# A change to a kernel

A Trainium2 kernel in Tile. Each change is traced through the code before it is run; then its result is given, and at the end why.

## The inputs

From the reference program:

~~~python
D_MODEL = 1024
BATCH = 1
SEQ = 1024
DEPTH = 1
HEAD_DIM = 64
A_Q_HEADS = 8
A_KV_HEADS = 2
A_GROUP = A_Q_HEADS // A_KV_HEADS
A_WINDOW = 128
B_HEADS = 8
B_BRANCHES = ((128, 1), (512, 4), (2048, 16))
ROT_DIM = HEAD_DIM // 4
ROPE_THETA = 500000.0
D_FF = 4 * D_MODEL
A_Q_W = A_Q_HEADS * HEAD_DIM
A_KV_W = A_KV_HEADS * HEAD_DIM
B_W = B_HEADS * HEAD_DIM
MIX_W = A_Q_W + B_W
IN_W = A_Q_W + 2 * A_KV_W + 3 * B_W
N_MOD = 6
BLOCK = 128
EPS = 1e-6
NEG_INF = -1e30
kernel_name = 'hybrid_swa_sink_dilated_sqrelu_block'
_drawn_inputs = setup_inputs
def setup_inputs(seed: int = 0) -> dict:
    key = jax.random.key(seed)
    ks = jax.random.split(key, 17)
    f32 = jnp.float32
    def gain(k, n):
        return 1.0 + 0.05 * jax.random.normal(k, (DEPTH, n), f32)
    x = jax.random.normal(ks[0], (BATCH, SEQ, D_MODEL), f32)
    c = jax.random.normal(ks[1], (BATCH, D_MODEL), f32)
    offsets = jax.random.randint(ks[2], (BATCH, 1), 0, 1024, dtype=jnp.int32)
    positions = offsets + jnp.arange(SEQ, dtype=jnp.int32)[None, :]
    w_ada = jax.random.normal(ks[3], (DEPTH, D_MODEL, N_MOD * D_MODEL), f32) * D_MODEL ** -0.5
    b_ada = 0.02 * jax.random.normal(ks[4], (DEPTH, N_MOD * D_MODEL), f32)
    g_attn_pre = gain(ks[5], D_MODEL)
    g_attn_post = gain(ks[6], D_MODEL)
    w_in = jax.random.normal(ks[7], (DEPTH, D_MODEL, IN_W), f32) * D_MODEL ** -0.5
    sink_a = jax.random.normal(ks[8], (DEPTH, A_Q_HEADS), f32)
    g_mix_a = gain(ks[9], A_Q_W)
    g_mix_b = gain(ks[10], B_W)
    w_out = jax.random.normal(ks[11], (DEPTH, MIX_W, D_MODEL), f32) * MIX_W ** -0.5
    g_mlp_pre = gain(ks[12], D_MODEL)
    g_mlp_post = gain(ks[13], D_MODEL)
    w_up = jax.random.normal(ks[14], (DEPTH, D_MODEL, D_FF), f32) * D_MODEL ** -0.5
    w_down = jax.random.normal(ks[15], (DEPTH, D_FF, D_MODEL), f32) * D_FF ** -0.5
    return {'x': x, 'c': c, 'positions': positions, 'w_ada': w_ada, 'b_ada': b_ada,
            'g_attn_pre': g_attn_pre, 'g_attn_post': g_attn_post, 'w_in': w_in,
            'sink_a': sink_a, 'g_mix_a': g_mix_a, 'g_mix_b': g_mix_b, 'w_out': w_out,
            'g_mlp_pre': g_mlp_pre, 'g_mlp_post': g_mlp_post, 'w_up': w_up, 'w_down': w_down}
def setup_inputs(seed=0):
    import zlib
    import numpy as np
    out = dict(_drawn_inputs(seed))
    spreads = {}
    factors = {'sink_a': 8.0, 'g_mix_a': 2.867, 'g_mix_b': 3.076}
    for name, (base, spread) in spreads.items():
        noise = np.random.default_rng([zlib.crc32(name.encode()), seed]).standard_normal(out[name].shape)
        drawn = base * np.exp(spread * noise) if base else spread * noise
        out[name] = __import__('jax').numpy.asarray(drawn.astype(out[name].dtype))
    for name, factor in factors.items():
        out[name] = (out[name] * factor).astype(out[name].dtype)
    return out
~~~

## The kernel

This version passes the check below. Parts that the changes do not touch are left out, as marked.

~~~python
from contextlib import ExitStack
from functools import partial
import numpy as np
import concourse.bass as bass
import concourse.tile as tile
from concourse import mybir
from concourse._compat import with_exitstack
F32 = mybir.dt.float32
F32R = mybir.dt.float32r
I32 = mybir.dt.int32
BF16 = mybir.dt.bfloat16
AF = mybir.ActivationFunctionType
# ... lines 13 to 15 left out
P = 128
D = 1024
S = 1024
KC = D // P
TB = S // P
# ... lines 21 to 26 left out
def _split_const(value, top, bits, count):
    parts, rest, unit = [], value, 2.0 ** (top - bits)
    for _ in range(count):
        q = np.floor(rest / unit) * unit
        parts.append(float(q))
        rest -= q
        unit /= 2.0 ** bits
    return parts
# ... lines 35 to 53 left out
PARTS_B = (((0, 64, 2, "q", 0, 2), (1, 64, 2, "k", 0, 2)), ((0, 64, 2, "q", 1, 2), (1, 64, 2, "k", 1, 2)), ())
PARTS_A = (((0, 64, 2, "q", 0, 4), (1, 64, 2, "k", 0, 1)), ((0, 128, 1, "q", 1, 2),), ((0, 64, 1, "q", 2, 4),))
FIRST_B = [*range(0, 8), *range(16, 24), *range(8, 16), *range(24, 32)]
ROWS_B = [FIRST_B[r // 2] if r % 2 == 0 else 32 + r // 2 for r in range(64)]
ROWS_A = [r // 4 if r % 4 == 0 else 16 + 3 * (r // 4) + r % 4 - 1 for r in range(64)]
def _columns():
    out = []
    for u in range(6):
        if u > 1:
            q = [512 + 128 * u + 64 * h for h in range(2)]
            k, v = [x + 512 for x in q], [x + 1024 for x in q]
            parts, rows = PARTS_B, ROWS_B
        else:
            g = u
            q, k, v = [256 * g + 64 * h for h in range(4)], [512 + 64 * g], [640 + 64 * g]
            parts, rows = PARTS_A, ROWS_A
        for c in range(3):
            got = [h + d for h in v for d in range(64)] if c == 2 else []
            got = [0] * (P - len(got)) + got
            for p, n, step, whose, row, ds in parts[c]:
# ... lines 74 to 77 left out
def _host(inputs):
# ... lines 79 to 92 left out
    h["positions"] = np.ascontiguousarray(inputs["positions"][0].reshape(TB, P).T)
# ... lines 94 to 137 left out
class Sched:
# ... lines 139 to 149 left out
        o.dur, o.emit, o.deps, o.takes, o.gives = dur, emit, deps, takes, gives
        o.prio, o.after, o.kind, o.ev, o.gone = prio, after, kind, Ev(), False
# ... lines 152 to 154 left out
    def op(self, eng, dur, emit, deps=(), **kw):
        o = self.step(dur, emit, deps, **kw)
        o.alts = None
        if isinstance(eng, str):
            self.queue[eng].append(o)
        else:
            o.alts = dict(zip(eng, zip(dur, emit)))
            for e in eng:
                self.queue[e].append(o)
        return o.ev
# ... lines 165 to 186 left out
    def give_out(self, e, o, start):
# ... lines 188 to 192 left out
        end = start + dur
        if e == "SP":
            self.clk[e] = start + 0.62 * o.n
            self.dma = max(self.dma, start + 1.1) + max(dur, 0.62 * (o.n - 1))
            end = self.dma + 0.8
        else:
            self.clk[e] = end
        o.ev.t = end
        o.ev.eng = e
        o.gone = True
        for r, n in o.gives:
            r.give(end, n, e)
        self.end = end
# ... lines 206 to 281 left out
def t_dv(n):
    return 0.066 + 0.00104 * n
# ... lines 284 to 290 left out
AP_DV = 0.066
@with_exitstack
def hybrid_block(ctx: ExitStack, tc: tile.TileContext, x, positions, w_mod, w_ada, b_ada, g_attn_post, w_in, w_out,
# ... lines 294 to 296 left out
    V, A, G, T = nc.vector, nc.scalar, nc.gpsimd, nc.tensor
# ... lines 298 to 320 left out
    r_u, r_raw, r_h2, r_wo, r_s1, r_pre = Res(0), Res(0), Res(0), Res(0), Res(0), Res(2)
# ... lines 322 to 340 left out
    cosw = const.tile([P, TB, 8], F32, name="cosw")
    sinw = const.tile([P, TB, 2, 8], F32, name="sinw")
    nsink = const.tile([P, 8], F32, name="nsink")
    ssq = const.tile([P, TB], F32, name="ssq")
    rstd = const.tile([P, TB], F32, name="rstd")
# ... lines 346 to 351 left out
    x2_dram = [dram.tile([P, D], F32, name=f"x2_dram{i}") for i in range(TB)]
# ... lines 353 to 375 left out
    def load(emit, nbytes, deps=(), takes=(), prio=5, gives=(), after=None, n=1):
        return op("SP", nbytes / (345e3 if prio > -500 else 370e3), emit, deps, takes=takes, prio=prio, gives=gives, after=after, n=n)
# ... lines 378 to 387 left out
    posi = p0.tile([P, TB], I32, name="posi")
    posf = p0.tile([P, TB], F32, name="posf")
# ... lines 390 to 392 left out
    order0 += [("x", t) for t in range(4, TB)]
    for k in range(1, KC):
        order0 += [(k, 1), (k, 0)] + {1: [("w", 1)], 2: [("w", 2)], 3: [("w", 3)], 4: [("w", 4)], 5: [("w", 5)]}.get(k, [])
    beside = {a for n, a in enumerate(a for a in order0 if a[0] not in ("w", "x")) if n % 3 == 0}
# ... lines 397 to 404 left out
    def in_turn(emit, nbytes, ring):
        before, mine = gone[0], Ev()
# ... lines 407 to 409 left out
        return load(emit, nbytes, [before], takes=[(ring, 1)] if ring else [], prio=pri(), after=issued)
    e_c = load(lambda: nc.sync.dma_start(head[:], consts[:, 0:HEAD]), 106496, prio=pri())
# ... lines 412 to 420 left out
    def load_x(tb):
        def emit():
            x_t[tb] = p0.tile([P, 1024], F32, name="x_sb", tag="x_sb", bufs=TB)
# ... lines 424 to 426 left out
    def load_w(u, i, prio=None, deps=()):
# ... lines 428 to 432 left out
        else:
            w_rawe[u, i] = load(emit, 262144, deps, takes=[(r_wst, 1)], prio=prio)
    def split_w(*a):
# ... lines 436 to 438 left out
        def lo(eng):
# ... lines 440 to 444 left out
        if a[0] == 0:
            w_e[a] = op("DVE", t_dv(512), lo(V), [e], gives=[(r_wst, 1)], prio=0)
        else:
            w_e[a] = op(("DVE", "POOL"), (t_dv(512), t_ptt(512)), (lo(V), lo(G)),
                        [e] + ([e_hl[KC - 1, 1]] if a[0] == 1 else []), gives=[(r_wst, 1)], prio=3)
    e_posi = load(lambda: nc.sync.dma_start(posi[:], positions), 4096, prio=-999.5)
# ... lines 451 to 492 left out
    e_pos = op("DVE", 0.1, lambda: V.tensor_copy(posf[:], posi[:]), [e_posi], prio=1)
    ang = p0.tile([P, TB, 8], F32, name="ang")
    kq = p0.tile([P, TB, 8], F32, name="kq")
    turn_steps = [(0.22, lambda: V.tensor_tensor(ang[:], posf[:].unsqueeze(2).to_broadcast([P, TB, 8]),
                                                 inv_f.unsqueeze(1).to_broadcast([P, TB, 8]), ALU.mult))]
    def turns(inv, parts):
        turn_steps.append((0.2, lambda: V.tensor_scalar(kq[:], ang[:], inv, ROUND, ALU.mult, ALU.add)))
        turn_steps.append((0.2, lambda: V.tensor_scalar(kq[:], kq[:], -ROUND, None, ALU.add)))
        for part in parts:
# ... lines 502 to 555 left out
    def mod_chunk(k, half):
        b = {}
        ks, ts = slice(k * P, (k + 1) * P), slice(4 * half, 4 * half + 4)
# ... lines 559 to 573 left out
        e = op("DVE", t_dv(512), lambda: V.tensor_tensor(hl, b["h"][:], hh.bitcast(F32), ALU.subtract), [eh, e],
               gives=[(r_h, 1)], prio=0)
        e_hh[k, half], e_hl[k, half] = eh, e
    for tb in range(TB):
# ... lines 578 to 586 left out
    e_rope = op("DVE", 0.15, lambda: V.tensor_scalar(sinw[:, :, 0], sinw[:, :, 1], -1.0, None, ALU.mult),
                [e, e_hl[2, 1]], prio=0)
    def tables(groups, place, r_place, r_bank, bank, deps):
        for i in range(2):
            b = {}
            def f_rows(i=i, b=b):
                t = b["t"] = place()[:].rearrange("p (b r) -> p b r", b=TB)
# ... lines 594 to 615 left out
    def evac(u, x, c, get_ps, done, r_bank):
        isb = u > 1
        parts = (PARTS_B if isb else PARTS_A)[c]
        cs = slice(512 * x, 512 * x + 512)
# ... lines 620 to 629 left out
        if c == 0:
# ... lines 631 to 638 left out
            e0 = e_rot[u, x] = op("DVE", 4 * t_dv(512) + 0.3, f_rope, [done] + e_tab[x], takes=[(r_stg, 1)],
# ... lines 640 to 644 left out
        elif parts:
            n = P if c < 2 else parts[-1][1]
# ... lines 647 to 653 left out
            eh = op("ACT", t_ps(512) + AP_COST, f_hi, [done, e_rot[u, x]], takes=[(r_stg, 1)], prio=2)
            el = op("DVE", t_dv(512) + AP_DV, f_lo, [eh], gives=[(r_bank, 1)] if c < 2 else [], prio=2)
        if parts:
            for whose in ("k", "q") if c == 0 else ("q", "k"):
                mine = [a for a in parts if a[3] == whose]
# ... lines 659 to 662 left out
                for s_ in ((0, 1) if not both else (None,)):
# ... lines 664 to 685 left out
                    e = load(f_st, by, [eh if s_ == 0 else el] + ([] if new else [e_new[u, x]]),
# ... lines 687 to 696 left out
        e = op("ACT", t_ps(512), f_vt, [done] + ([el] if parts else []), takes=[(r_vt, 1)], gives=[(r_bank, 1)], prio=2)
# ... lines 698 to 716 left out
        e = load(f_vd, 524288, [e], prio=-11)
# ... lines 718 to 721 left out
        e_vf[u] = load(f_vf, 524288, [e], takes=[(r_vf, 1)], prio=-11)
# ... lines 723 to 728 left out
    def proj_mm(ps, u, c, k, x, part):
        i, n = w_at(u, c, k)
        t, w = slice(k * P, (k + 1) * P), w_hl[u, i]
        n = slice(n * P, n * P + P)
# ... lines 733 to 751 left out
    def first_unit():
# ... lines 753 to 755 left out
        last = {w_at(0, c, k)[0]: i for i, (k, _, _, c) in enumerate(order)}
        accs[FILL] = acc_at[FILL][0].tile([P, 512], F32, name="acc", tag=acc_at[FILL][1])
        acc_at[FILL][2].free.pop()
        for i, (k, part, x, c) in enumerate(order):
# ... lines 760 to 812 left out
    def open_attention():
# ... lines 814 to 830 left out
        e_mask = load(lambda: nc.sync.dma_start(masks[:], consts[:, CW_MB:CW]), 724992, prio=-20)
# ... lines 832 to 845 left out
    def ada_piece(i, eng, accp, psum, r_ps, r_acc=None):
# ... lines 847 to 852 left out
        el = load(f_load, 524288, takes=[(r_stg, 1)], prio=20)
# ... lines 854 to 873 left out
        n0 = (g % 2) * 512
# ... lines 875 to 883 left out
        if row:
            gate, gp = (gate_d[0], g_attn_post) if g < 2 else (gate_d[1], g_mlp_post)
            def f_gl():
                ada.gate[g] = t = stage("gate_st")
                nc.sync.dma_start(t[:, 0:512], b_ada[0:1, col:col + 512].to_broadcast([P, 512]))
                nc.sync.dma_start(t[:, 512:1024], gp[0:1, n0:n0 + 512].to_broadcast([P, 512]))
            eg = load(f_gl, 524288, [e], takes=[(r_stg, 1)], prio=19)
# ... lines 891 to 893 left out
            e1 = op("DVE", t_dv(512), f_g1, [ef, eg], gives=[(r_ps, 1)], prio=4)
# ... lines 895 to 900 left out
            e2 = op("DVE", t_dv(512), f_g2, [e1], prio=4)
            e_mod[g] = load(lambda: nc.sync.dma_start(gate[:, n0:n0 + 512], ada.gate[g][:, 0:512]), 262144, [e2],
                            gives=[(r_stg, 1)], prio=18)
        else:
            k0 = n0 // P
# ... lines 906 to 917 left out
    items = [(u, qb) for u in range(2) for qb in range(TB)]
# ... lines 919 to 977 left out
    def s_far(i, it, rec):
# ... lines 979 to 991 left out
        for g, parts in enumerate(PARTS):
            dur = sum(2 * t_mm(n) for _, _, _, n in parts)
            def f_s(g=g, parts=parts):
# ... lines 995 to 1000 left out
                for w, j, c0, n in parts:
# ... lines 1002 to 1018 left out
            for w, j, _, n in parts:
# ... lines 1020 to 1026 left out
                em = op("DVE", t_dv(n) + 0.05, f_max, [e, e_mask],
                        gives=[(r_s, 1)] if (w, j) == parts[-1][:2] else [], prio=1)
# ... lines 1029 to 1065 left out
        for w in range(2):
            for j in range(4):
# ... lines 1068 to 1071 left out
                rec.e_p[w].append(op(("POOL", "DVE"), (t_pts(n) + 0.05, t_d2(n) + AP_DV + 0.2), (part(G), part(V)), [e], prio=1))
    def s_a_(i, it, rec):
# ... lines 1074 to 1086 left out
        for j in range(2):
# ... lines 1088 to 1098 left out
            e = pe_op("s", 0.47, f_s, deps, takes=[(r_s, 1)],
                      gives=([(r_q, 1)] if qb % 4 == 3 else []) + ([(r_k, 1)] if qb == TB - 1 else []) if j else [],
# ... lines 1101 to 1124 left out
    def t_pv(i, it, rec, ch, nch):
# ... lines 1126 to 1179 left out
        gives = [(r_ph, 1)]
        if last:
            nv = 0 if isb else int(it[1] in (4, TB - 1))
# ... lines 1183 to 1188 left out
        if isb:
# ... lines 1190 to 1198 left out
            e_o[i] = load(lambda: nc.sync.dma_start(o_dram[tp][2 + u, 64 * h:64 * h + 64], ob["ot"][:]), 65536, [e],
                          gives=[(r_ot, 1)], prio=-5)
        else:
# ... lines 1202 to 1216 left out
            e_o[i] = load(f_st, 131072, [e], gives=[(r_ot, 1)], prio=-5, n=2)
    def t_far(i, it, rec, ch, nch):
# ... lines 1219 to 1224 left out
        blocks = [(j0 + d, x) for _, j0, xs in runs for d, x in enumerate(xs)]
        N = len(blocks)
        def f_t():
            p = b["pt"] = pt.tile([P, 512], F32, name="pt_ps", tag="t")
            for n, (j, x) in enumerate(blocks):
# ... lines 1230 to 1245 left out
        def f_pv():
# ... lines 1247 to 1249 left out
            for m, (key, j0, xs) in enumerate(runs):
# ... lines 1251 to 1267 left out
        gives = [(r_ph, 1)]
# ... lines 1269 to 1288 left out
        def stored():
            e_far.t, e_far.eng = sc.end + 1.5, "SP"
        e_o[i] = load(f_st, 131072, [e], gives=[(r_ot, 1)], prio=-5, n=2, after=stored)
# ... lines 1292 to 1301 left out
    def load_wo():
# ... lines 1303 to 1306 left out
        for k in range(KC):
# ... lines 1308 to 1310 left out
            e = load(f_l, 524288, takes=[(r_stg, 1), (r_pre, 1)], prio=-8)
# ... lines 1312 to 1321 left out
            ph2.e_wo[k] = op(("DVE", "POOL"), (t_dv(D) + AP_DV, t_pts(D) + t_ptt(D)), (f_lo, f_lo2), [eh],
                             gives=[(r_stg, 1), (r_pre, 1)], prio=4, crit=-1)
        return True
    def begin_out():
# ... lines 1326 to 1332 left out
        ph2.e_gate = load(f_gate, 524288, [e_mod[0], e_mod[1], ph2.e_left], takes=[(r_stg, 1)], prio=-2.5)
        ph2.tb, ph2.parts = 0, []
# ... lines 1335 to 1360 left out
    def feed_out():
        tb = ph2.tb
        if tb < 2:
            if not ph2.parts:
                ph2.parts = [out_block(0), out_block(1)]
                for p_ in ph2.parts:
                    next(p_)
            if st.att >= 36:
                for p_ in ph2.parts:
                    list(p_)
                ph2.tb = 2
        elif tb < TB and st.att >= (36, 38, 40, 40)[tb // 2] and len(sc.pe.get("dense", [])) <= 10:
            list(out_block(tb))
            ph2.tb += 1
        return ph2.tb == TB
    pairs = []
    def free_pair(i):
        pairs.append(i)
        r_hl.give(sc.end)
# ... lines 1380 to 1382 left out
    def last_chain(b, ey, ex):
        hs = (slice(0, 512), slice(512, 1024))
# ... lines 1385 to 1391 left out
        def norm(col, e0, e1):
            def c(i):
                return b["st"][:, col + i:col + i + 1]
            e0 = op("DVE", 0.1, lambda: V.tensor_scalar(c(0), c(0), 1.0 / D, EPS, ALU.mult, ALU.add), [e0], **kw)
            e1 = op("DVE", 0.2, lambda: V.scalar_tensor_tensor(c(2), c(1), 1.0 / D, c(0), ALU.mult, ALU.add), [e0, e1],
                    **kw)
            eh = op("DVE", 0.1, lambda: V.tensor_scalar(c(1), c(2), -0.5, None, ALU.mult), [e1], **kw)
            e1 = op("ACT", 0.22, lambda: A.activation(c(2), c(2), AF.Sqrt), [e1, eh], **kw)
# ... lines 1400 to 1403 left out
            return op("DVE", 0.65, f1, [e1], **kw)
# ... lines 1405 to 1416 left out
        for i in range(2):
# ... lines 1418 to 1420 left out
            ew.append(op("DVE", t_dv(512) + AP_DV, f_x, [er, eg[i], ex, s0, s1], gives=[(r_stg, 1)] if i else [], **kw))
            es.append(sq(i, 4, [ew[i]] + es))
        e_x2[TB - 1] = load(lambda: nc.sync.dma_start(x2_dram[TB - 1][:], b["y"][:]), 524288, ew, prio=-2)
        er = norm(4, *es)
        return [op("ACT", t_as(512) + AP_COST, lambda: A.mul(b["xn"][:, hs[0]], b["y"][:, hs[0]], b["st"][:, 6:7]), [er],
                   **kw),
                op("DVE", t_d2(512) + AP_DV, lambda: V.tensor_scalar(b["xn"][:, hs[1]], b["y"][:, hs[1]], b["st"][:, 6:7],
                                                                     1.0, ALU.mult, ALU.mult), [er], **kw)]
    def out_block(tb):
        b = {}
        late = tb >= TB - 2
# ... lines 1432 to 1440 left out
        def front(g):
            m0, n = g[0], len(g)
            ks = slice(4 * m0, 4 * m0 + 4 * n)
# ... lines 1444 to 1451 left out
            el = load(f_lo, 262144 * n + 480000, deps + eo.get("ld", []), takes=[] if m0 else [(r_o_, 1)],
# ... lines 1453 to 1467 left out
            e1 = op("DVE", t_dv(512 * n), lambda: V.tensor_tensor(b["hl", m0][1], b["ot"][:, ks],
                                                                  b["hl", m0][0].bitcast(F32), ALU.subtract), [e], prio=2, crit=int(early))
            for m in g:
                eh[m], eo[m] = e, e1
            e = op("ACT", t_sb(512 * n), lambda: A.activation(b["ot"][:, ks], b["ot"][:, ks], AF.Square), [e1], prio=2)
# ... lines 1473 to 1483 left out
            e = pe_op("pm", 0.13 * n, f_pm, [e], takes=[(r_pm, 1)],
                      gives=[(r_u if late else r_o_, 1)] if 1 in g else [])
# ... lines 1486 to 1499 left out
        ex = load(f_lx, 524288, [ph2.e_left], takes=[(r_stg, 1)], prio=-3)
        ey = []
        if early or tb == TB - 1:
# ... lines 1503 to 1506 left out
        for n, m, k in order:
# ... lines 1508 to 1524 left out
            elif (n, m, k) == order[-1]:
                gives = [(r_u if late else ph2.r_ow, 2)]
            last = tb == TB - 1 and n == 1
# ... lines 1528 to 1539 left out
            else:
# ... lines 1541 to 1543 left out
                ey.append(op("DVE", t_dv(512) + AP_DV, f_yb, [e, ea[n], er[1]], gives=[(r_b, 1)], prio=0))
# ... lines 1545 to 1559 left out
        if tb < TB - 1:
            e = op("ACT", t_sb(D) + AP_COST, f_sq(0, True), ey, prio=1)
            e = norm(0, e)
            e = op("DVE", t_dv(D), lambda: V.scalar_tensor_tensor(b["y"][:], b["y"][:], b["st"][:, 1:2], ph2.gate[:],
                                                                  ALU.mult, ALU.mult), [e, ph2.e_gate],
                   prio=1)
            e = op("DVE", t_dv(D), lambda: V.tensor_tensor(b["y"][:], b["y"][:], b["xt"][:], ALU.add), [e, ex],
                   gives=[(r_stg, 1)], prio=1)
            e_x2[tb] = load(lambda: nc.sync.dma_start(x2_dram[tb][:], b["y"][:]), 524288, [e], prio=-2)
# ... lines 1569 to 1577 left out
        ph2.pending_y = getattr(ph2, "pending_y", []) + [(exn[0], exn[1], e_x2[tb], r_u if late else ph2.r_y)]
        et = []
        for kg in range(2):
# ... lines 1581 to 1585 left out
            et.append(pe_op("xt", 0.43, f_t, [exn[kg], ph2.e_open], takes=[(r_t, 1)],
                            gives=[(r_u if tb == TB - 1 else ph2.r_xn, 1)] if kg else []))
        half, tq = divmod(tb, TB // 2)
# ... lines 1589 to 1626 left out
    ml = Tok()
    ml.seq = [(h, p) for h in range(2 * NW) for p in (ORDER if h < 2 * NW - 1 else LAST)]
    ml.fed = ml.begun = ml.done = 0
    ml.y, ml.e_y, ml.st = {}, {}, {}
    halves = {}
    e_sd = {}
    class Join:
        def __init__(self, ring, n, users):
            self.ring, self.n, self.users = ring, n, users
        def hit(self):
            self.users -= 1
            if not self.users:
                if self.ring:
                    self.ring.give(sc.end, self.n)
# ... lines 1641 to 1653 left out
    def load_raw(h, q):
# ... lines 1655 to 1658 left out
        for j in range(2):
# ... lines 1660 to 1668 left out
            t.e_b[q].append(load(emit, 524288, deps, takes=[(r_raw, 1)], prio=50 + h))
    def flat(x):
        return x[:] if len(x.shape) == 2 else x.rearrange("p k n -> p (k n)")
    def split(prio, rec, side, src, deps, free, pieces=None):
        out = rec.hl[side] = [None, None]
        evs = [None, None]
        for i, c in enumerate(pieces or (slice(0, 512),)):
            for j in range(2):
# ... lines 1677 to 1684 left out
                def lo(j=j, c=c):
# ... lines 1686 to 1696 left out
                e1 = op("ACT", t_as(n), hi, d + was[:1] * bool(i), takes=[] if i else [(r_hl, 1)], prio=prio,
                        crit=1 if pieces else 0)
                evs[j] = [e1, op("DVE", t_dv(n), lo, [e1] + was[1:] * bool(i), prio=prio,
# ... lines 1700 to 1715 left out
    def sums(h, p):
# ... lines 1717 to 1720 left out
        if p == "P1":
# ... lines 1722 to 1729 left out
            elif not up_:
                u = half(h - 1)
                t.a, t.e_a, t.ring = dict(u.c), {}, r_u
                t.new = ring_r
            if h == 0 or not up_:
                fr.update({"S1": joins(r_s1 if h else t.ring, 2), "S3": joins(t.ring, 1), "S2": joins(t.ring if h else r_u, 2),
# ... lines 1736 to 1740 left out
        sum_ = partial(add_up, 10 + ml.seq.index((h, p)))
        if p == "P6":
# ... lines 1743 to 1747 left out
            elif own_a:
                sum_(t.a, t.e_a, ea, r_s1, t.new, "S1", "21", "22", ALU.add, [fr["A22"]], None, None)
                sum_(t.a, t.e_a, ea, t.ring, None, "S3", "11", "21", ALU.subtract, [], [[e] for e in t.e_a["S1"]], "21")
                sum_(t.a, t.e_a, ea, t.ring, None, "S2", "S1", "11", ALU.subtract, [fr["S1"]],
                     [x + [t.e_a["S3"][j]] for j, x in enumerate(t.sp["A", "11"])], "11")
# ... lines 1753 to 1759 left out
    def prep(h, p, rec):
# ... lines 1761 to 1765 left out
        pr = 10.5 + ml.seq.index((h, p))
# ... lines 1767 to 1787 left out
    PIECES = (slice(0, 3 * P), slice(3 * P, 4 * P))
    def pair(x):
        return x if len(x.shape) == 3 else two(x)
    def first_sums(t):
        pr = 10 + ml.seq.index((0, "P6"))
# ... lines 1793 to 1796 left out
        for i, c in enumerate(PIECES):
            for j in range(2):
# ... lines 1799 to 1810 left out
                e1 = op("DVE", t_dv(2 * (c.stop - c.start)), f_s1, [t.e_a[q][2 + i] for q in ("21", "22")] +
                        [x for x in [last.get((1, j))] if x], takes=[] if i else [(r_h2, 1)], prio=pr,
                        after=t.free["A22"][j].hit if i else None)
                e2 = op("DVE", t_dv(2 * (c.stop - c.start)), f_s2, [e1, t.e_a["11"][3]] +
                        [x for x in [last.get((2, j))] if x], takes=[] if i else [(r_u, 1)], prio=pr, after=after)
                last[1, j], last[2, j] = e1, e2
                t.e_a["S2"].append(e2)
                if i:
                    t.e_a["S1"].append(e1)
# ... lines 1820 to 1827 left out
    def sc_give(r):
        r.give(sc.end)
    def add_up(prio, tiles, evs, ev, ring, new, out, x, y, alu, free, before, place, crit=0):
# ... lines 1831 to 1846 left out
    def store_parts(rec, p, eA):
        i = ORDER.index(p)
        e_sd[i] = []
        for j in range(2):
            for s in range(2):
                def emit(j=j, s=s):
                    nc.sync.dma_start(s_dram[i][2 * j + s][:], rec.hl["A"][j][s].bitcast(F32))
                e_sd[i].append(load(emit, 524288, [eA[j][s]], prio=30, after=rec.join[j].hit))
    def load_parts(rec, p):
# ... lines 1856 to 1858 left out
        for j in range(2):
# ... lines 1860 to 1864 left out
            evs.append([load(emit, 1048576, e_sd[i][2 * j:2 * j + 2], takes=[(r_hl, 1)], prio=40)])
        return evs
    def load_t4(rec, deps):
        rec.hl["B"] = [[None, None], [None, None]]
        evs = []
        for j in range(2):
# ... lines 1871 to 1875 left out
            evs.append([load(emit, 1048576, e_t4[2 * j:2 * j + 2] + deps, takes=[(r_hl, 1)], prio=40)])
        return evs
    e_t4 = []
    def make_t4(j):
        b, ev = {}, {}
        w = NW - 1
        for q in ("11", "12", "22", "21"):
# ... lines 1883 to 1887 left out
            ev[q] = load(emit, 524288, [], takes=[(r_stg, 1)], prio=60)
        e = ev["11"]
        for x, y in (("12", "11"), ("22", "12"), ("21", "22")):
            e = op("DVE", t_dv(D), lambda x=x, y=y: V.tensor_tensor(b[x][:], b[x][:], b[y][:], ALU.subtract),
                   [e, ev[x]], gives=[(r_stg, 1)], prio=300)
# ... lines 1893 to 1896 left out
        e_t4.append(load(lambda: nc.sync.dma_start(t4_dram[2 * j][:], b["hi"][:]), 524288, [eh], prio=61))
        def f_lo():
            b["lo"] = stage("t4_lo")
            V.tensor_tensor(b["lo"][:].bitcast(F32R), b["21"][:], b["hi"][:], ALU.subtract)
        el = op("DVE", t_dv(D), f_lo, [eh], takes=[(r_stg, 1)], gives=[(r_stg, 1)], prio=300)
        e_t4.append(load(lambda: nc.sync.dma_start(t4_dram[2 * j + 1][:], b["lo"][:]), 524288, [el],
                         gives=[(r_stg, 2)], prio=61))
    def feed_t4():
        n = len(e_t4) // 2
        if ada.i >= 32 and ml.begun >= 26 + 6 * n:
            make_t4(n)
        return len(e_t4) == 4
    def product(h, p):
        t = half(h)
        up_ = h % 2 == 0
        q = ml.seq.index((h, p))
# ... lines 1913 to 1928 left out
        if (h, p) in (ml.seq[-1], (0, "P2")):
            order.sort()
        for m, k in order:
# ... lines 1932 to 1942 left out
            def after(m=m, k=k):
                if (m, k) == order[0]:
                    ml.begun = q + 1
                if m == 3 and k % 2:
                    rec.join[k // 2].hit()
            deps = rec.e_hl[k // 2] + ([t.e_bank[ch][m]] if k == 0 and not starts else [])
            e = dense(0.69, f_mm, deps, takes=[(r_b, 1)] if starts and k == 0 else [], after=after)
            if k == 3:
                t.e_bank[ch][m] = (read_up if up_ else read_down)(h, p, m, e, ps, [(r_b, 1)] if ends else [])
        if q + 1 < len(ml.seq):
            sums(*ml.seq[q + 1])
    def read_up(h, p, m, e, ps, gives):
        t, q = half(h), GOES_TO[p]
        j = m // 2
        first = p in ("P1", "P6", "P5", "P4")
        if first and m == 0:
            t.c[q], t.e_c[q] = [None, None], [None] * 4
        def z():
            if t.c[q][j] is None:
                t.c[q][j] = ring_l(f"u_{q}", F32)
            return two(t.c[q][j])[:, m % 2]
        takes = [(r_u, 1)] if first and m % 2 == 0 else []
        if p == "P4":
            er = op("ACT", t_ps(512), lambda: A.activation(z(), ps[m][:], AF.Relu), [e], takes=takes, gives=gives,
                    prio=0)
            e0 = er
        elif first:
            t.e_c[q][m] = op("ACT", t_ps(512), lambda: A.copy(z(), ps[m][:]), [e], takes=takes, gives=gives, prio=1)
            return t.e_c[q][m]
        else:
            e0 = op("DVE", t_dv(512), lambda: V.tensor_tensor(z(), z(), ps[m][:], ALU.add), [e, t.e_c[q][m]],
                    gives=gives, prio=1)
            er = op("ACT", t_as(512), lambda: A.activation(z(), z(), AF.Relu), [e0], prio=1)
        t.e_c[q][m] = op("ACT", t_as(512), lambda: A.activation(z(), z(), AF.Square), [er], prio=1)
        return e0
    def read_down(h, p, m, e, ps, gives):
        q = GOES_TO[p]
        tb, n = 4 * (int(q[0]) - 1) + m, int(q[1]) - 1
        cs = slice(512 * n, 512 * n + 512)
        def y():
            if tb not in ml.y:
                ml.y[tb] = ring_r(f"yacc{tb}")
            return ml.y[tb][:, cs]
        if (tb, n) not in ml.e_y:
            e = op(("ACT", "DVE"), (t_ps(512), t_dv(512)),
                   (lambda: A.copy(y(), ps[m][:]), lambda: V.tensor_copy(y(), ps[m][:])),
                   [e] + ([ml.e_y[tb, 1 - n]] if (tb, 1 - n) in ml.e_y else []),
                   takes=[(r_h2, 1)] if (tb, 1 - n) not in ml.e_y else [], gives=gives, prio=1)
        else:
            e = op("DVE", t_dv(512), lambda: V.tensor_tensor(y(), y(), ps[m][:], ALU.add), [e, ml.e_y[tb, n]],
                   gives=gives, prio=-1 if (h, p) == ml.seq[-1] else 1)
        ml.e_y[tb, n] = e
        if h == 2 * NW - 1 and p in ("P2", "P3", "P7", "P4"):
            finish(tb, n, e)
        return e
    def finish(tb, n, e):
        first = tb not in ml.st
        s = ml.st.setdefault(tb, Tok())
        cs = slice(512 * n, 512 * n + 512)
        def f_sq():
            if first:
                s.t = small.tile([P, 4], F32, name="st3", tag="st3", bufs=TB)
            A.activation(ph2.junk[:, :512], ml.y[tb][:, cs], AF.Square, accum_out=s.t[:, n:n + 1])
        late = 0 if tb >= TB // 2 and not first else 100
        esq = op("ACT", t_as(512) + 0.19, f_sq, [e] + ([] if first else [s.e0]), prio=1 + late)
        if first:
            s.e0 = esq
            s.n0 = n
            s.yg = {n: lambda: ml.y[tb][:, cs]}
            s.eg = [op("DVE", t_dv(512), lambda: V.tensor_tensor(ml.y[tb][:, cs], ml.y[tb][:, cs], ml.gate[:, cs],
                                                                 ALU.mult), [esq, ml.e_gate], prio=4 + late)]
            def f_lx():
                s.x = stage("x2_sb") if tb < TB // 2 else ring_r("x2_sb")
                nc.sync.dma_start(s.x[:], x2_dram[tb][:])
            r = r_stg if tb < TB // 2 else r_raw
            s.ex = load(f_lx, 524288, [e_x2[tb]], takes=[(r, 1)], prio=900 + tb)
            return
        def f_g():
            s.g = ring_l("yg", F32)
            V.tensor_tensor(s.g[:, 0:512], ml.y[tb][:, cs], ml.gate[:, cs], ALU.mult)
        s.yg[n] = lambda: s.g[:, 0:512]
        s.eg.append(op("DVE", t_dv(512), f_g, [e, ml.e_gate], takes=[(r_u, 1)], prio=1 + late))
        e = op("DVE", 0.16, lambda: V.scalar_tensor_tensor(s.t[:, 2:3], s.t[:, 0:1], D * EPS, s.t[:, 1:2],
# ... lines 2026 to 2040 stand in the diff
            return False
        for q in RAW:
            load_raw(0, q)
        t = half(0)
        t.free.update({"11": joins(r_raw, 2), "T1": joins(r_s1, 2), "B22": joins(r_raw, 3)})
        sum_ = partial(add_up, 9, crit=-1)
        eb = events(0)[1]
        sum_(t.b, t.e_b, eb, r_s1, ring_r, "T1", "12", "11", ALU.subtract, [t.free["11"]], None, None)
        sum_(t.b, t.e_b, eb, r_raw, ring_r, "T2", "22", "T1", ALU.subtract, [t.free["B22"], t.free["T1"]], None, None)
        return True
    def feed_mlp():
        if st.out_done < TB or 0 not in halves:
            return False
        while ml.fed < len(ml.seq) and ml.fed <= ml.begun + 1:
            h, p = ml.seq[ml.fed]
            product(h, p)
            if h + 1 < 2 * NW and p in ("P5", "P7"):
                for q in ("11", "21") if p == "P5" else ("12", "22"):
                    load_raw(h + 1, q)
            ml.fed += 1
        return ml.fed == len(ml.seq)
    def feed_ada2():
        if ada.i < 32:
            if ada.i >= NADA and ml.begun > 8 + 2 * (ada.i - NADA):
                ada_piece(ada.i, V, lambda: stage("ada_acc"),
                          lambda: px.tile([P, 512], F32, name="ada_ps", tag="x"), r_x, r_stg)
                ada.i += 1
            return False
        def f_gate():
            ml.gate = ring_r("gate_m")
            nc.sync.dma_start(ml.gate[:], gate_d[1][:])
        ml.e_gate = load(f_gate, 524288, [e_mod[6], e_mod[7]], takes=[(r_h2, 1)], prio=17)
        return True
    sc.launch += [open_raw, feed_mlp, feed_ada2, feed_t4]
    LEAD = 0.8
    def prefer():
        if st.d < 5.99 and st.d - st.a < LEAD:
            return ("post", "misc", "pm", "mod", "fin", "xt", "tab", "dense", "pv", "s", "t")
        return ("post", "misc", "pm", "mod", "fin", "xt", "tab", "pv", "s", "t", "dense")
    sc.run(prefer)
    left = [o.kind or o.emit for q in list(sc.queue.values()) + list(sc.pe.values()) for o in q]
    assert not left and ml.fed == len(ml.seq) and ml.done == TB, (len(left), left[:5], ml.fed, ml.done, st.__dict__)
def kernel(**inputs):
    import concourse.bacc as _bacc
    import concourse.tile as _tile
    from concourse import mybir as _mybir
    from concourse.bass_utils import run_bass_kernel_spmd as _run
    nc = _bacc.Bacc("TRN2", target_bir_lowering=False, num_devices=1, dynamic_dma_scratch_size=1024)
    arrays, args = {}, []
    for name, a in _host({n: np.asarray(a) for n, a in inputs.items()}).items():
        arrays[f"in_{name}"] = a
        args.append(nc.dram_tensor(f"in_{name}", a.shape, _mybir.dt.from_np(a.dtype), kind="ExternalInput").ap())
    o = nc.dram_tensor("out_x", (1, S, D), F32, kind="ExternalOutput").ap()
    with _tile.TileContext(nc) as tc:
        hybrid_block(tc, *args, o)
    r = _run(nc, [arrays], core_ids=[0])
    return r.results[0]["out_x"]
~~~

## The check

Each version is built for the chip and then run in the instruction-level simulator with its race detector on. The run must end, and the outputs must be finite and agree with the reference within bounds. A version can fail by a data race, a semaphore race, a deadlock, NaN or inf, wrong values, a read of memory that it has not written, or a refusal by the build. The simulator fills memory that was never written with NaN and refuses most reads of bytes that still belong to an earlier tile. Tile gives a tile its slot at its first write; tiles of one tag take their slots in the order in which the code first writes them, while other ready work may be reordered; a deadlock over slots is found when the kernel is built.

## Change 1, to the kernel above

~~~diff
--- before.py
+++ after.py
@@ -2026,15 +2026,19 @@
                                                            ALU.add, ALU.add), [esq, s.e0],
                prio=late)
         e = op("POOL", 0.9, lambda: G.tensor_tensor(s.t[:, 3:4], s.t[:, 2:3], nhalf[:, :1], ALU.pow), [e], prio=0)
-        for i, hf in enumerate((s.n0, 1 - s.n0)):
-            e1 = op("DVE", t_dv(512) + AP_DV, lambda hf=hf: V.scalar_tensor_tensor(
-                s.x[:, 512 * hf:512 * hf + 512], s.yg[hf](), s.t[:, 3:4], s.x[:, 512 * hf:512 * hf + 512],
+        parts = 2 if tb == TB - 1 else 1
+        w = 512 // parts
+        for i in range(2 * parts):
+            hf, lo = (s.n0, 1 - s.n0)[i // parts], w * (i % parts)
+            c = slice(512 * hf + lo, 512 * hf + lo + w)
+            e1 = op("DVE", t_dv(w) + AP_DV, lambda hf=hf, lo=lo, c=c: V.scalar_tensor_tensor(
+                s.x[:, c], s.yg[hf]()[:, lo:lo + w], s.t[:, 3:4], s.x[:, c],
                 ALU.mult, ALU.add), [e, s.ex] + s.eg, prio=late)
-            def sent(i=i):
-                ml.done += i
-            load(lambda hf=hf: nc.sync.dma_start(out[tb * P:(tb + 1) * P, 512 * hf:512 * hf + 512],
-                                                 s.x[:, 512 * hf:512 * hf + 512]), 262144, [e1],
-                 gives=[(r_u, 1)] if i else [], prio=-1, after=sent)
+            end = i == 2 * parts - 1
+            def sent(end=end):
+                ml.done += end
+            load(lambda c=c: nc.sync.dma_start(out[tb * P:(tb + 1) * P, c], s.x[:, c]), 262144 // parts, [e1],
+                 gives=[(r_u, 1)] if end else [], prio=-1, after=sent)
     RAW = ("11", "12", "22", "21")
     def open_raw():
         if not hasattr(ph2, "right") or len(e_x2) < 4:
~~~

### Trace

1. The diff has one hunk, in the tail of `finish(tb, n, e)`.
 - The loop `for i, hf in enumerate((s.n0, 1 - s.n0))` becomes `for i in range(2 * parts)`, with `parts = 2` only for `tb == TB - 1`, and `w = 512 // parts`.
 - The DVE `scalar_tensor_tensor` now works on `s.x[:, c]`, `s.yg[hf]()[:, lo:lo + w]` and `s.t[:, 3:4]`. Buffers touched: the x2 tile, `ml.y[tb]` or the `yg` tile, and the `st3` tile.
 - `sent` adds `end` instead of `i` to `ml.done`.
 - The store writes `out[tb * P:(tb + 1) * P, c]` from `s.x[:, c]`, with byte count `262144 // parts`. The ring give `(r_u, 1)` moves from `if i` to `if end`.
 - No new tile, tag, PSUM bank or semaphore is named.

2. Index run for `tb` from 0 to 6: `parts = 1`, `w = 512`, `range(2)`.
 - i = 0: `(s.n0, 1 - s.n0)[0]` is `s.n0`, `lo = 512 * (0 % 1) = 0`, and `c = slice(512*hf, 512*hf + 512)`.
 - i = 1: hf is `1 - s.n0`, lo = 0, and c is the other half. `end = (i == 1)`.
 The instructions equal the old ones, except that `s.yg[hf]()` gets a further slice `[:, 0:512]`, which covers all 512 columns of either source.

3. Index run for `tb = 7`: `parts = 2`, `w = 256`, `range(4)`. Suppose `s.n0 = 0`.
 - i = 0: hf = 0, lo = 0, c = 0:256.
 - i = 1: hf = 0, lo = 256, c = 256:512.
 - i = 2: hf = 1, lo = 0, c = 512:768.
 - i = 3: hf = 1, lo = 256, c = 768:1024.
 With `s.n0 = 1` the order is 512:768, 768:1024, 0:256, 256:512. The four slices are disjoint and cover 1024 columns either way. Is any output column missed or written twice? No: rows 896:1024 are written once per column.

4. Late binding of closures. `emit` callables run when the scheduler picks the step, after the Python loop has ended. Which names are read late?
 - The compute lambda binds `hf=hf, lo=lo, c=c`. It also reads `w`, `s` and `tb` freely. `w` is set once per call of `finish` and not rebound in the printed lines, so the late read gives 256 or 512 as intended.
 - The store lambda binds `c=c`; `tb` is the parameter of this call.
 - `sent` binds `end=end`.
 - `parts` is used only at once. It is a local of `finish`, so the `parts` of other functions is not altered.
 Does the hunk rebind `c` or `e` under an older closure? `f_sq` and `f_g` read `cs`, `tb`, `n` and `s`, not `c` or `lo`. The Pool lambda reads `s` and `nhalf`. The name `e` is a deps value in a list built at once, and the loop assigns `e1`, not `e`. No closure sees a wrong value.

5. The slice operand. `s.yg[hf]()` has two forms: `ml.y[tb][:, cs]` for the first half, and `s.g[:, 0:512]` for the other. `s.yg = {n: lambda: ml.y[tb][:, cs]}` belongs to the first call of `finish`, with that call's own `cs` for n = `s.n0`; its columns are in the same half as `512 * hf`.
 Slicing again with `[:, lo:lo + w]` slices an AP. The kernel does the same elsewhere, as in `two(t.c[q][j])[:, m % 2]` and `sinv`-style views, and the AP page shows that a slice returns an AP. The shapes are [128, 256] for source, out and addend alike. For lo = 256 the source columns are `512*hf + 256` onward, matching `c`. Values agree column for column.

6. Engine legality. VectorE reads two SBUF tensors plus a [128, 1] scalar. All tiles span partitions 0 to 127, so both inputs start in the same quadrant. The column slices start at multiples of 1024 bytes within their tiles, aligned to fp32. Output equals the second input exactly (`s.x[:, c]` in place), as before, so there is no shifted overlap. Two tensor inputs rule out a 2-port mode, as the Trainium skill says of tensor-tensor work on the Vector engine. That operand pair is thus no new hazard.

7. Dependencies. Each compute has `[e, s.ex] + s.eg`: the Pool power, the x2 load, and both gated products. All four pieces carry the full list, so none can be emitted before `f_lx` has made `s.x` or `f_g` has made `s.g`. Each store depends on its own `e1`. The store reads a quarter of `s.x` while later computes write other quarters. Disjoint bytes of `s.x` need no order between the store's read and the DVE write here, and where bytes do meet, Tile derives the waits from its access history. Is there a race with a DMA reading 0:256 and DVE writing 256:512? The byte ranges do not meet.

8. Ring accounting is the place where a count can break.
 - Before: `gives=[(r_u, 1)] if i else []` gave one `r_u` for the second half's store. Now `end` is true for i = 1 (parts 1) or i = 3 (parts 2), so one give per tb. It pairs with the single `takes=[(r_u, 1)]` of `f_g`.
 - `end` is a bool; `ml.done += end` adds 0 or 1. Old: `i` summed 0 + 1 = 1. New: one per tb, total 8, meeting `ml.done == TB`. Had `sent` kept `i`, the sum would be 6 for tb 7; it did not.

9. Is the give at the last piece early? `s.g` (slot of the `r_u` ring) is read by the computes with hf = `1 - s.n0`, namely i = 2 and 3. The give comes with the store of i = 3. Could the scheduler emit store 3 before compute 2? Computes share priority `late` on DVE, and the selection lines are left out. For tb 7, which is the last to finish or among the last, a later taker of `r_u` would be another `finish` whose `f_g` first writes a new `yg` tile.
 If compute 2 were emitted after that write, it would read a released tile. Computes 2 and 3 have the same deps, the same queue and equal priority, and compute 2 is appended first; store 3 waits for compute 3. An equal-ready tie going to the first in the queue is the expected choice, though the rule itself is not printed. The old code did not have this exposure: its one compute that read `s.g` came before the store with the give.
 How much `r_u` demand remains? `finish` is called for `h == 2 * NW - 1`, the last half, and there are at most 8 takes. With `tb = 7`, the second half comes from one of the last products. Few or no takes follow, so even a swap has little to hit.

10. The x2 tile for tb 7 uses `ring_r("x2_sb")` with `r_raw`, and no give is printed in these lines before or after. The tile is read by four stores rather than two; its release follows all accessors by Tile's generated releases. No later taker depends on a count from here.

11. DMA shape. The destination `out[896:1024, c]` is 128 rows of 1024 bytes, above 512 B per run, so no small-write case arises. `out` is sliced in two dimensions exactly as before. Descriptors are far under 65,535 per engine. Four DMAs instead of two on SP add two completion increments, whose semaphores Tile makes.

12. The cost-model side: `262144 // 2 = 131072` and `t_dv(256)` move predicted times, and with them possibly the order in which the scheduler picks the steps. The final assert `not left` holds, as every added op has satisfiable deps and only the pre-existing ring take.

13. Weighing. Values, indices, closure bindings, ring gives and `ml.done` all close. The riskiest new access is the pair of reads of `s.g` before the give, closed in effect by `end = i == 2 * parts - 1`, which places the give on the store after the last read. The residual risk is the unprinted tie rule. The forecast is that the version passes.

Verdict before the run: it passes the check (chance of passing: 95 in 100).

### Result

The version passed the check. It also gave the right result on a Trainium2 chip.

## Why change 1 passed

A near version read memory that it had not written, or went out of bounds:

~~~text
RuntimeError: Attempt to read data for sbuf tensor st3_9776 (id: 910) accessed memory that's uninitialized
~~~

From that version to this one:

~~~diff
--- before.py
+++ after.py
@@ -2027,16 +2027,16 @@
                prio=late)
         e = op("POOL", 0.9, lambda: G.tensor_tensor(s.t[:, 3:4], s.t[:, 2:3], nhalf[:, :1], ALU.pow), [e], prio=0)
-        n = 2 if tb == TB - 1 else 1
-        w = 512 // n
-        for i in range(2 * n):
-            hf, lo = (s.n0, 1 - s.n0)[i // n], w * (i % n)
+        parts = 2 if tb == TB - 1 else 1
+        w = 512 // parts
+        for i in range(2 * parts):
+            hf, lo = (s.n0, 1 - s.n0)[i // parts], w * (i % parts)
             c = slice(512 * hf + lo, 512 * hf + lo + w)
             e1 = op("DVE", t_dv(w) + AP_DV, lambda hf=hf, lo=lo, c=c: V.scalar_tensor_tensor(
                 s.x[:, c], s.yg[hf]()[:, lo:lo + w], s.t[:, 3:4], s.x[:, c],
                 ALU.mult, ALU.add), [e, s.ex] + s.eg, prio=late)
-            end = i == 2 * n - 1
+            end = i == 2 * parts - 1
             def sent(end=end):
                 ml.done += end
-            load(lambda c=c: nc.sync.dma_start(out[tb * P:(tb + 1) * P, c], s.x[:, c]), 262144 // n, [e1],
+            load(lambda c=c: nc.sync.dma_start(out[tb * P:(tb + 1) * P, c], s.x[:, c]), 262144 // parts, [e1],
                  gives=[(r_u, 1)] if end else [], prio=-1, after=sent)
     RAW = ("11", "12", "22", "21")
~~~

The change needs a new local for the number of pieces inside `finish(tb, n, e)`. The easiest break is to reuse a name that a queued closure still reads. `f_sq` runs after `finish` has returned and reads `n` then, in `accum_out=s.t[:, n:n + 1]`. The line `parts = 2 if tb == TB - 1 else 1` leaves the parameter alone, so the two calls for a block write columns 0 and 1 of `st3`. The scalar step then reads `s.t[:, 0:1]` and `s.t[:, 1:2]`.

The near version wrote `n = 2 if tb == TB - 1 else 1`. The first call returns before that line, so its `n` survives. In the second call `f_sq` sees 2 for `tb == 7`, so the sum goes to column 2 and one of columns 0 and 1 stays unwritten. For other blocks it sees 1, which is wrong whenever `s.n0` is 1. The message names an uninitialized read of `st3_9776`. It gives neither block nor reading instruction, so the scalar step's read is the likely one. The rule, from the code, is Python's late binding of closure variables.

The indices, the single `(r_u, 1)` give and `ml.done += end` also hold.

The trace in hindsight. Step 4 decided it: it lists `n` among the names `f_sq` reads and finds that no closure sees a wrong value. It asks only about `c` and `e`, though, and never says that a rebound `n` would misplace the sum; step 13 ranks the `s.g` give as riskiest instead.

Step 5 is unsupported in "`sinv`-style views": no such name is printed; the nearest printed name is the tile `sinw`, and `sinw[:, :, 0]` slices a tile rather than an AP. Its conclusion stands on the other example. Step 4 is false where it says that the compute lambda reads `tb`: its own body reads `w` and `s` freely, and `tb` is read only inside the lambda that the first call stored in `s.yg`.

Steps 8 and 3 recount correctly: 0 + 1 + 2 + 3 = 6, and four 256-column slices cover 1024. Step 9 rested on the left-out selection rule; the pass shows no harm on the schedule built. Its claim that a late compute 2 "would read a released tile" does not fit the rule that step 10 itself states, that a tile's release follows all its accessors.

To carry over. When a change adds a local to a function whose closures are run later, check that its name is not a parameter or variable that an earlier closure still reads, such as `n` in `f_sq`.
